# A change to a kernel

A Trainium2 kernel in raw Bass. Each change is traced through the code before it is run; then its result is given, and at the end why.

## The inputs

From the reference program:

~~~python
D_MODEL = 1024
BATCH = 1
SEQ = 256
DEPTH = 2
CHUNK = 64
CONV_CH = 512
CONV_WIDTH = 3
GLA_HEADS = 4
GLA_DK = 64
GLA_DV = 128
GLA_KW = GLA_HEADS * GLA_DK
GLA_VW = GLA_HEADS * GLA_DV
GATE_RANK = 16
GATE_NORMALIZER = 16.0
GATE_LOG_MIN = -1.0
MIX_WIDTH = CONV_CH + GLA_VW
IN_WIDTH = 3 * CONV_CH + 2 * GLA_KW + 2 * GLA_VW + GATE_RANK
IN_SPLITS = (
    CONV_CH,
    2 * CONV_CH,
    3 * CONV_CH,
    3 * CONV_CH + GLA_KW,
    3 * CONV_CH + 2 * GLA_KW,
    3 * CONV_CH + 2 * GLA_KW + GLA_VW,
    3 * CONV_CH + 2 * GLA_KW + 2 * GLA_VW,
)
D_FF = 2816
N_EXPERTS = 8
TOP_K = 2
D_FF_EXPERT = 2816
N_DENSE = (DEPTH + 1) // 2
N_MOE = DEPTH // 2
DEEPNORM_ALPHA = (2.0 * DEPTH) ** 0.25
DEEPNORM_BETA = (8.0 * DEPTH) ** -0.25
LN_EPS = 1e-5
RMS_EPS = 1e-6
N_A = DEPTH // 2
N_B = DEPTH - N_A
PLE_DIM = 256
FOX_HEADS = 16
FOX_HEAD_DIM = D_MODEL // FOX_HEADS
FOX_IN = 3 * D_MODEL + FOX_HEADS
FOX_GATE_BIAS = 3.0
MLA_HEADS = 16
QK_NOPE_DIM = 128
BLOCK_Q = 128
def setup_inputs(seed=0):
    out = dict(first_inputs(seed))
    for name, value in second_inputs(seed + 1).items():
        if name != "x":
            out[name + "_2"] = value
    return out
def setup_inputs(seed=0):
    import zlib
    import numpy as np
    out = dict(_drawn_inputs(seed))
    spreads = {}
    factors = {'gk_b': 8.0,
     'gla_norm_w': 5.828,
     'ple_b_gate_2': 8.0,
     'fox_b_f_2': 44.576,
     'mla_q_norm_2': 8.0,
     'kv_norm_2': 8.0}
    for name, (base, spread) in spreads.items():
        noise = np.random.default_rng([zlib.crc32(name.encode()), seed]).standard_normal(out[name].shape)
        drawn = base * np.exp(spread * noise) if base else spread * noise
        out[name] = __import__('jax').numpy.asarray(drawn.astype(out[name].dtype))
    for name, factor in factors.items():
        out[name] = (out[name] * factor).astype(out[name].dtype)
    return out
~~~

## The kernel

This version passes the check below. Parts that the changes do not touch are left out, as marked.

~~~python
from contextlib import ExitStack
from functools import partial
import numpy as np
import concourse.bass as bass
from concourse import mybir
F32 = mybir.dt.float32
F32R = mybir.dt.float32r
U32 = mybir.dt.uint32
ALU = mybir.AluOpType
ACT = mybir.ActivationFunctionType
AX = mybir.AxisListType
P = 128
S = 256
T = S // P
D = 1024
# ... lines 16 to 35 left out
EXPERTS = 8
# ... lines 37 to 56 left out
RING = 6
# ... lines 58 to 121 left out
    half = ROPE // 2
# ... lines 123 to 159 left out
        new.free, new.src = self.free + e.get("free", 0), self.src + e.get("src", 0)
# ... lines 161 to 163 left out
def stages():
    plan = [("start", 0), ("ada", 0)]
# ... lines 166 to 183 left out
def build(nc, I, out):
    plan = stages()
    tallies = [Tally()]
    for kind, _ in plan:
        tallies.append(tallies[-1].after(kind))
    steps = [(kind, arg, t, plan[max(i - 1, 0)][0]) for i, ((kind, arg), t) in enumerate(zip(plan, tallies))]
    def woven(i):
        kinds = [plan[j][0] if j < len(plan) else None for j in range(i, i + 4)]
        if kinds[0] == "ln" and kinds[1] == "trs8":
            return i + 1
        if kinds[0] == "ln" and kinds[1:3] == ["mod", "trs8"]:
# ... lines 195 to 200 stand in the diff
    def split_in_tail(i):
        return plan[i][0] == "ffn" and plan[i + 2][0] == "trs8" and plan[i + 3][0] in ("fox", "ple")
    def split_early(i):
        kind, _, n, _ = steps[i + 1]
        if kind in ("gla", "fox", "out1", "out2", "ple", "ffn"):
            return kind, n
        return None, None
    with ExitStack() as ctx:
        def sb(name, cols, dt=F32, rows=P):
            return ctx.enter_context(nc.sbuf_tensor(name, [rows, cols], dt))
        def sem(name):
            return ctx.enter_context(nc.semaphore(name))
        G = ctx.enter_context(nc.psum_tensor("G", [P, 2, 512], F32))
        TB = ctx.enter_context(nc.psum_tensor("TB", [P, 2, 512], F32))
        A = ctx.enter_context(nc.psum_tensor("A", [P, 4, 512], F32))
# ... lines 216 to 225 left out
        small = sb("small", 296)
# ... lines 227 to 230 left out
        crowded = sb("crowded", 1, U32)
# ... lines 232 to 237 left out
        def split_tensor(name, cols, at):
# ... lines 239 to 241 left out
        pick = split_tensor("pick", 2 * S, pack_at)
# ... lines 243 to 252 left out
        l_hi = [sb(f"l_hi{j}", 1024, F32R) for j in range(2)]
        l_lo = [sb(f"l_lo{j}", 1024, F32R) for j in range(2)]
# ... lines 255 to 264 left out
        def C(name):
            a, b = CONST_COLS[name]
            return con[:, a:b]
# ... lines 268 to 279 left out
        src = area(4096, T, D)
# ... lines 281 to 340 left out
        dec = small[:, 52:60].rearrange("p (t a c) -> p t a c", t=T, a=2)
        condT = small[:, 60:68]
        one = small[0:1, 68:69]
        c_row = hbuf[0:1, :]
        nmax = small[:, 76:78]
        rsum = small[:, 80:112].rearrange("p (t h) -> p t h", t=T)
        rinv = small[:, 112:144].rearrange("p (t h) -> p t h", t=T)
        logit = small[:, 144:160].rearrange("p (t e) -> p t e", t=T)
# ... lines 349 to 354 stand in the diff
        idxf = small[:, 184:200].rearrange("p (t e) -> p t e", t=T)
        route = small[:, 200:216].rearrange("p (t e) -> p t e", t=T)
        rtmp = small[:, 216:232].rearrange("p (t e) -> p t e", t=T)
        slotid = rtmp
        slot_w = small[:, 248:250]
        member = small[:, 232:248].rearrange("p (t e) -> p t e", t=T)
        amax = small[:, 256:272].rearrange("p (i h) -> p i h", i=PROBS)
# ... lines 362 to 366 left out
        acc_free = sem("acc_free")
        down_used = sem("down_used")
        act_ready = sem("act_ready")
        dve_ready = sem("dve_ready")
        pool_ready = sem("pool_ready")
        src_ready = sem("src_ready")
        dve_step = sem("dve_step")
# ... lines 374 to 443 left out
        moe_lo = sem("moe_hidden_lo_ready")
        moe_packed = sem("moe_packed_out_ready")
# ... lines 446 to 451 stand in the diff
        moe_back = sem("moe_put_back_ready")
        moe_picked = sem("moe_pick_ready")
        moe_gathered = sem("moe_gathered")
        moe_u_hi = sem("moe_u_hi_ready")
        moe_u_lo = sem("moe_u_lo_ready")
        moe_cleared = sem("moe_sum_cleared")
        moe_src_hi = sem("moe_src_hi_ready")
        moe_src_lo = sem("moe_src_lo_ready")
# ... lines 460 to 499 left out
        def linear_bank(c, b):
            return (TB if c % 2 else G)[:, b, :]
        def gla_bank(c, b):
# ... lines 503 to 508 stand in the diff
            return divmod(i, groups)
        def bank_filled(vcols):
# ... lines 511 to 524 left out
        def _(sp):
# ... lines 526 to 693 left out
        def _(pe):
# ... lines 695 to 705 left out
            def mm(o, lhsT, rhs, start, stop):
                return nc.tensor.matmul(o, lhsT, rhs, start=start, stop=stop, skip_group_check=True)
            def tok(t):
                return slice(t * P, (t + 1) * P)
# ... lines 710 to 766 left out
            def keep_clock(count, bank, cols=512):
                for _ in range(count):
                    mm(bank[:, 0:cols], ident, con[:, 0:cols], True, True)
# ... lines 770 to 905 left out
            def run_dense(n, second_half, latent):
# ... lines 907 to 952 left out
                def down_product(j, c):
                    if j == 0:
                        pe.wait_ge(acc_free, n.free)
# ... lines 956 to 1007 left out
            def run_packed(n):
# ... lines 1009 to 1032 left out
                def turn(p, e, u):
# ... lines 1034 to 1039 left out
                    for f in range(unit_chunks(u)):
                        last = nc.tensor.transpose(TB[:, unit % 2, tok(f)], gated[:, unit % 2, tok(f)], ident)
                    last.then_inc(moe_turned, 1)
                def turn_picks(p):
                    for e in range(2):
                        for t in range(T):
                            last = nc.tensor.transpose(TB[:, 1, tok(2 * e + t)],
                                                       pick[:, t * S + e * P:t * S + e * P + P].bitcast(F32), ident)
                    last.then_inc(moe_back_turned, 1)
# ... lines 1049 to 1058 stand in the diff
                    pe.wait_ge(moe_packed, 2 * p + e + 1)
                    pe.wait_ge(moe_packed_lo, 2 * p + e + 1)
                    if t and bank == 2 * e:
                        pe.wait_ge(moe_added, 2 * (2 * p + e) + 1)
                    for half in range(2):
                        cols = slice(half * 512, half * 512 + 512)
                        back = put_back[:, e * S + t * P:e * S + t * P + P]
                        mm(A[:, bank + half, :], back, packed_hi[:, cols], True, False)
                        last = mm(A[:, bank + half, :], back, packed_lo[:, cols], False, True)
                    last.then_inc(moe_scattered, 1)
                def gather(p, j):
                    if j == 0:
                        pe.wait_ge(moe_picked, p + 1)
# ... lines 1072 to 1092 stand in the diff
                        up_piece(p, "gate", e, u, q, 0)
                def ups(p, e, u):
                    unit = p * 2 * UNITS + e * UNITS + u
                    if unit:
# ... lines 1097 to 1112 stand in the diff
                            if u in (1, 2) and (p or e):
                                scatter(*((p, 0) if e else (p - 1, 1)), u - 1, 0 if e else 2)
                            if e == 0 and u == 3:
# ... lines 1116 to 1214 left out
            for index, (kind, arg, n, before) in enumerate(steps):
# ... lines 1216 to 1234 left out
                elif kind == "tr8":
# ... lines 1236 to 1240 left out
                    for t in range(T):
                        keep_clock(fill[t], G[:, 1, :])
                        pe.wait_ge(src_ready, n.src - T + t + 1)
# ... lines 1244 to 1287 left out
                elif kind == "gla":
# ... lines 1289 to 1310 left out
                    def running_sums(t):
                        if t:
                            pe.wait_ge(gla_dec_ready, arg + 1)
                        bank = A[:, 1 - t, :]
                        mm(bank[:, 0:KW], C("cum"), gk[:, t, :], True, True)
                        mm(bank[:, KW:2 * KW], C("suffix"), gk[:, t, :], True, True).then_inc(gla_cum, 1)
# ... lines 1317 to 1343 left out
                    def heads_out(t):
                        pe.wait_ge(gla_state, 2 * arg + t + 1)
                        bank = A[:, 1 - t, :]
# ... lines 1347 to 1358 left out
                    def conv_sum(t):
# ... lines 1360 to 1366 left out
                        mm(o, C("shift2"), proj[:, t, C_H:C_H + CONV], False, True).then_inc(gla_conv, 1)
# ... lines 1368 to 1398 left out
                    if n.free:
                        pe.wait_ge(acc_free, n.free)
                    low_product()
                    linear(n, 6, uhv, ulv, 2, open_banks(n), gla_bank, g_done, True, between=between)
                elif kind in ("out1", "out2"):
                    pe.wait_ge(t_evac, n.tg)
                    pe.wait_ge(acc_free, n.free)
# ... lines 1406 to 1419 left out
                elif kind == "moe":
                    pe.wait_ge(t_evac, n.tg)
                    pe.wait_ge(dve_ready, n.dve)
# ... lines 1423 to 1426 left out
                    with pe.Else():
                        pe.wait_ge(acc_free, n.free)
                        pe.drain().then_inc(moe_used, RING)
                        with pe.Fori(0, PAIRS) as i:
                            run_all(n, i)
                elif kind == "router":
# ... lines 1433 to 1435 left out
                    for k in range(KD):
                        cols = slice(k * EXPERTS, (k + 1) * EXPERTS)
                        last = mm3(G[0:EXPERTS, n.g % 2, 0:S], rout_hi[:, cols], rout_lo[:, cols], uhv[:, k, :], ulv[:, k, :],
                                   k == 0, k == KD - 1)
                    last.then_inc(g_done, 1)
                    pe.wait_ge(g_read, n.g + 1)
                    for t in range(T):
# ... lines 1443 to 1448 stand in the diff
                        open_g(g)
                        last = mm(G[:, g % 2, 0:EXPERTS], C("tri"), member[:, t, :], True, t == 0)
                        if t:
                            mm(G[:, g % 2, 0:EXPERTS], ones, member[:, 0, :], False, True)
# ... lines 1453 to 1458 stand in the diff
                    wv = slot(n.w, KD, KVLORA + ROPE)
                    pe.wait_ge(acc_free, n.free)
# ... lines 1461 to 1464 left out
                elif kind == "kvturn":
                    pe.wait_ge(dve_ready, steps[KV_AT][2].dve + 3)
                    transposes(n.tg, [ckv[:, t, tok(k)] for k in range(2) for t in range(T)])
                    transposes(n.tg + 1, [krd[:, t, :] for t in range(T)])
                elif kind == "fox":
                    pe.wait_ge(t_evac, n.tg)
                    def gate_products(c, q):
                        if (c, q) == (1, 3):
                            pe.wait_ge(gate_lo_ready, 1)
                            pe.wait_ge(s_attn, 64)
                            pe.wait_ge(acc_free, n.free)
# ... lines 1476 to 1483 left out
                        if (c, q) == (3, 3):
                            pe.wait_ge(dve_ready, n.dve + 2)
# ... lines 1486 to 1499 left out
                elif kind == "mla":
# ... lines 1501 to 1503 left out
                    pe.wait_ge(acc_free, n.free)
# ... lines 1505 to 1522 left out
                    pe.wait_ge(dve_ready, n.dve + 3)
# ... lines 1524 to 1532 left out
                elif kind == "ple":
# ... lines 1534 to 1538 left out
                    pe.wait_ge(acc_free, n.free)
# ... lines 1540 to 1548 left out
        def _(act):
# ... lines 1550 to 1552 left out
            def link(ins):
                step[0] += 1
                ins.then_inc(act_step, 1)
                act.wait_ge(act_step, step[0])
            def evac(tg, dst, cols=4 * P, rows=P, func=ACT.Copy, scale=1.0):
                act.wait_ge(t_done, tg + 1)
                nc.scalar.activation(flat(dst), TB[0:rows, tg % 2, 0:cols], func, scale=scale).then_inc(t_evac, 1)
            def log_gate(g, dst, cols):
# ... lines 1561 to 1563 left out
                nc.scalar.activation(dst, dst, ACT.Ln, bias=1.0).then_inc(act_ready, 1)
            def sum_squares(g, t, h, cols, junk, signal):
                ins = nc.scalar.activation(junk, G[:, g % 2, h * cols:(h + 1) * cols], ACT.Square,
                                           accum_out=ssq[:, t, h:h + 1])
                if signal:
                    ins.then_inc(act_ready, 1)
            def attention(tg0, max0):
                for i in range(GROUPS + 2):
                    if i >= 2:
                        evac(tg0 + i - 2, pbT[:, i % 2])
                    if i < GROUPS:
# ... lines 1575 to 1581 left out
                        last.then_inc(act_ready, 1)
# ... lines 1583 to 1598 left out
            def gather_rows(group, bank):
# ... lines 1600 to 1602 left out
                nc.scalar.activation(ada_rows[:, :], bank, ACT.Copy).then_inc(ada_rows_ready, 1)
            def rounder(n, past, third_free, by_tile=False):
                def piece(j, c, q):
# ... lines 1606 to 1628 left out
                    nc.scalar.activation(to[:, :], raw, ACT.Copy).then_inc(hi_ready, 1)
                return piece
            def run_packed(n, next_piece):
                def round_piece(p, at):
                    raw, full, _, _ = raw_piece(n, at)
                    loaded, per_pair = raw_loads(at)
                    act.wait_ge(full, p * per_pair + loaded)
                    nc.scalar.activation(w_hi[at % RING][:, :], raw, ACT.Copy).then_inc(hi_ready, 1)
                def silu(p, e, u, bank, cols):
# ... lines 1638 to 1640 left out
                    nc.scalar.activation(sg[:, 0:cols], G[:, bank, 0:cols], ACT.Silu).then_inc(moe_silu, 1)
                def turned(p, e, u):
# ... lines 1643 to 1645 left out
                    nc.scalar.activation(hth[:, 0:cols], TB[:, unit % 2, 0:cols], ACT.Copy).then_inc(moe_hi, 1)
                def back(p):
# ... lines 1648 to 1650 left out
                    nc.scalar.activation(put_back[:, :], TB[:, 1, :], ACT.Copy) \
                        .then_inc(moe_back, 1)
                def outputs(p, e):
                    if p or e:
                        act.wait_ge(moe_scattered, 2 * (2 * p + e))
                    nc.scalar.activation(packed_hi[:, :], A[:, 2 * e:2 * e + 2, :].rearrange("p h c -> p (h c)"), ACT.Copy) \
                        .then_inc(moe_packed, 1)
# ... lines 1658 to 1664 stand in the diff
                    act.wait_ge(moe_used, p * PAIR + at + 1)
                    if kind == "gate" and q == 3:
                        silu(p, e, u, 0, WCOLS)
# ... lines 1668 to 1701 left out
            def run_all(n, i):
                def round_piece(at):
                    raw, full, _, _ = raw_piece(n, at)
# ... lines 1705 to 1707 left out
                    nc.scalar.activation(w_hi[at % RING][:, :], raw, ACT.Copy).then_inc(hi_ready, 1)
                def behind(at):
# ... lines 1710 to 1712 left out
                    act.wait_ge(moe_used, i * PAIR + (at + 1 + RING))
# ... lines 1714 to 1734 left out
            def run_dense(n, tail):
                piece = dense_rounder(n)
                def silu(c, t):
                    act.wait_ge(g_done, c * 2 + (n.g + t + 1))
                    nc.scalar.activation(sgt[:, t, :], G[:, t, 0:FU], ACT.Silu).then_inc(act_ready, 1)
                def turned(j, c):
                    act.wait_ge(t_done, c + (n.tg + 1))
                    nc.scalar.activation(hth[:, :], TB[:, (n.tg + j) % 2, :], ACT.Copy).then_inc(act_ready, 1)
                def turned_tile(t):
# ... lines 1744 to 1746 left out
                    nc.scalar.activation(hth[:, :].rearrange("p (f s) -> p f s", f=2)[at],
                                         TB[:, tg % 2, :].rearrange("p (f s) -> p f s", f=2)[at], ACT.Copy) \
                        .then_inc(act_ready, 1)
# ... lines 1750 to 1777 left out
            def read_bank(g, dst, cols):
                act.wait_ge(g_done, g + 1)
                nc.scalar.activation(flat(dst), G[:, g % 2, 0:cols], ACT.Copy).then_inc(g_read, 1)
# ... lines 1781 to 1788 left out
            for index, (kind, arg, n, before) in enumerate(steps):
                if kind == "start":
                    act.wait_ge(c_turned, 1)
                    nc.scalar.activation(condT, TB[:, 0, 0:KD], ACT.Silu).then_inc(cond_ready, 1)
# ... lines 1793 to 1834 left out
                elif kind == "gla":
# ... lines 1836 to 1841 left out
                    def exponentials(t):
                        act.wait_ge(gla_cum, T * arg + t + 1)
                        bank = A[:, 1 - t, :]
# ... lines 1845 to 1953 left out
        def _(pool):
# ... lines 1955 to 1985 left out
            def link(ins):
                steps_done[0] += 1
                ins.then_inc(pool_step, 1)
                pool.wait_ge(pool_step, steps_done[0])
# ... lines 1990 to 2009 left out
            for index, (kind, arg, n, _) in enumerate(steps):
# ... lines 2011 to 2014 left out
                elif kind == "ln":
# ... lines 2016 to 2019 left out
                    pool.wait_ge(src_ready, n.src + (4 if folded else 2))
# ... lines 2021 to 2039 left out
        def _(dve):
            V = nc.vector
            step = [0]
            def link(ins):
                step[0] += 1
                ins.then_inc(dve_step, 1)
                dve.wait_ge(dve_step, step[0])
# ... lines 2047 to 2052 left out
            def log_sigmoid(g, scratch, cols, a):
                dve.wait_ge(act_ready, a)
                V.scalar_tensor_tensor(out=scratch, in0=G[:, g % 2, 0:cols], scalar=0.0, in1=scratch,
                                       op0=ALU.min, op1=ALU.subtract).then_inc(g_read, 1)
                dve.wait_ge(g_read, g + 1)
            def mean_eps(t, width, size, a):
                dve.wait_ge(act_ready, a)
                V.tensor_scalar(ve[:, t, 0:width], ssq[:, t, 0:width], 1.0 / size, RMS_EPS,
                                ALU.mult, ALU.add).then_inc(dve_ready, 1)
# ... lines 2062 to 2069 left out
            def attention(n, g0, tg0, max0, fox):
                banks = bank_filled(FOX_D if fox else VH)
                mask = con[:, CONST_COLS["open"][0]:CONST_COLS["causal"][1]]
                for i in range(GROUPS + 4):
                    if i < GROUPS:
# ... lines 2075 to 2080 left out
                        bank = G[:, (g0 + i) % 2].rearrange("p (h s) -> p h s", h=len(heads))
                        shut = (mask if t else C("causal")).unsqueeze(1).to_broadcast([P, len(heads), cols])
                        if fox:
                            V.tensor_tensor(part, bank, shut, ALU.add).then_inc(g_read, 1)
                        else:
                            V.scalar_tensor_tensor(out=part, in0=bank, scalar=float((NOPE + ROPE) ** -0.5), in1=shut,
                                                   op0=ALU.mult, op1=ALU.add).then_inc(g_read, 1)
# ... lines 2088 to 2093 left out
                dve.wait_ge(acc_free, n.free + len(banks))
            def weighted(n, at, t, b, fox):
# ... lines 2096 to 2099 left out
                V.tensor_tensor((src if fox else src2)[:, t, b * 512:(b + 1) * 512].rearrange("p (h d) -> p h d", h=size),
                                A[:, 2 * t + b if fox else b, :].rearrange("p (h d) -> p h d", h=size),
                                rinv[:, t, heads].unsqueeze(2).to_broadcast([P, size, width]), ALU.mult) \
                    .then_inc(acc_free, 1)
            def linear_rest(n, c, q, slots=range(6)):
                at = q % 2
                dve.wait_ge(hi_ready, n.lo + 4 * c + q + 1)
                V.tensor_tensor(l_lo[at][:, :], wide[(n.w + slots[c]) % RW][:, q * 1024:(q + 1) * 1024],
                                l_hi[at][:, :].bitcast(F32), ALU.subtract).then_inc(lo_ready, 1)
            def add_rows(l, group, banks, js=range(4)):
                for j in js:
# ... lines 2111 to 2114 left out
                    V.tensor_tensor(dst, banks[j % len(banks)], dst, ALU.add).then_inc(ada_read, 1)
# ... lines 2116 to 2126 left out
            def resters(n, units, past, by_tile=False):
                def piece(j, c, q):
# ... lines 2129 to 2134 left out
                        count = down_pieces(c, q - 4, units)
                        if by_tile and j == units - 1:
                            to = q - 4
# ... lines 2138 to 2143 stand in the diff
                    V.scalar_tensor_tensor(out=xt, in0=xt, scalar=mv[:, t, 0:1], in1=lnp[:, 0:D],
                                           op0=ALU.subtract, op1=ALU.mult).then_inc(x_centred, 1)
                else:
                    dve.wait_ge(x_centred, T * layer + t + 1)
                    V.scalar_tensor_tensor(out=xt, in0=xt, scalar=rstd[:, t, 0:1], in1=lnp[:, D:2 * D],
                                           op0=ALU.mult, op1=ALU.add).then_inc(x_ready, 1)
            def run_packed(n, next_rest, norm):
                def rest(p, at):
                    dve.wait_ge(hi_ready, n.lo + p * PAIR + at + 1)
                    V.tensor_tensor(w_lo[at % RING][:, :], raw_piece(n, at)[0], w_hi[at % RING][:, :].bitcast(F32),
                                    ALU.subtract).then_inc(lo_ready, 1)
# ... lines 2155 to 2159 left out
                def turned(p, e, u):
# ... lines 2161 to 2163 left out
                    V.tensor_tensor(htl[:, 0:cols], TB[:, unit % 2, 0:cols], hth[:, 0:cols].bitcast(F32),
                                    ALU.subtract).then_inc(moe_lo, 1)
                def add(p, e, t, bank):
# ... lines 2167 to 2171 left out
                    else:
                        V.tensor_tensor(moe_sum[:, t, :], moe_sum[:, t, :], acc, ALU.add).then_inc(moe_added, 1)
                def picks(p):
                    for e in range(2):
                        col = 2 * p + e
                        for t in range(T):
                            last = V.tensor_scalar(pick[:, t * S + e * P:t * S + e * P + P], C("slots"),
                                                   slotid[:, t, col:col + 1], None, ALU.is_equal)
                    last.then_inc(moe_picked, 1)
                def slot_weights(p):
# ... lines 2182 to 2188 stand in the diff
                    V.tensor_tensor(packed_lo[:, :], A[:, 2 * e:2 * e + 2, :].rearrange("p h c -> p (h c)"),
                                    packed_hi[:, :].bitcast(F32), ALU.subtract).then_inc(moe_packed_lo, 1)
# ... lines 2191 to 2197 stand in the diff
                    if kind == "gate" and q == 3 and unit_before(e, u):
                        turned(p, *unit_before(e, u))
                    if kind == "up" and q == 1 and u in (1, 2) and (p or e):
                        add(*((p, 0) if e else (p - 1, 1)), u - 1, 0 if e else 2)
# ... lines 2202 to 2209 left out
                    if kind == "both" and q == 3:
                        product(p, e, u, G[:, 1, FU:2 * FU], FU)
                        if e and p < PAIRS - 1:
                            gathered(p + 1, 0)
                            slot_weights(p + 1)
                    if kind == "down" and e == 1 and u == UNITS - 2:
                        if q == 1:
                            turned(p, 1, UNITS - 1)
                        if q < 3 and p < PAIRS - 1:
                            gathered(p + 1, q + 1)
# ... lines 2220 to 2238 stand in the diff
                            next_rest(0, 0, q)
                    behind(PAIRS - 1, at)
                next_rest(0, 0, 3)
                def last_add(t):
                    add(PAIRS - 1, 1, t, 2 - 2 * t)
                    dve.wait_ge(moe_added, 4 * PAIRS - 1 + t)
                norm(last_add)
            def run_all(n, i):
                def rest(at):
                    dve.wait_ge(hi_ready, i * PAIR + (n.lo + at + 1))
                    V.tensor_tensor(w_lo[at % RING][:, :], raw_piece(n, at)[0], w_hi[at % RING][:, :].bitcast(F32),
                                    ALU.subtract).then_inc(lo_ready, 1)
# ... lines 2251 to 2263 left out
                def behind(at):
# ... lines 2265 to 2267 left out
                    dve.wait_ge(moe_used, i * PAIR + (at + 1 + RING))
# ... lines 2269 to 2287 left out
            def run_dense(n, tail, after_first, dense):
                piece = resters(n, NU, 0, True)
                def product(c, t):
                    dve.wait_ge(act_ready, c * 3 + (n.act + t + 1))
                    V.tensor_tensor(hid[:, 0, t, :], sgt[:, t, :], G[:, t, FU:2 * FU], ALU.mult).then_inc(g_read, 1)
                def turned(j, c):
                    dve.wait_ge(act_ready, c * 3 + (n.act + 3))
                    V.tensor_tensor(htl[:, :], TB[:, (n.tg + j) % 2, :], hth[:, :].bitcast(F32), ALU.subtract) \
                        .then_inc(t_evac, 1)
                def turned_tile(t):
                    tg = n.tg + NU - 1 + t
                    dve.wait_ge(act_ready, n.act + 3 * NU + t)
                    at = (slice(None), slice(None), slice(t * P, (t + 1) * P))
                    V.tensor_tensor(htl[:, :].rearrange("p (f s) -> p f s", f=2)[at],
                                    TB[:, tg % 2, :].rearrange("p (f s) -> p f s", f=2)[at],
                                    hth[:, :].rearrange("p (f s) -> p f s", f=2)[at].bitcast(F32),
                                    ALU.subtract).then_inc(t_evac, 1)
# ... lines 2305 to 2346 left out
            def lower_half(kind, n, i, groups, before=None):
# ... lines 2348 to 2351 left out
                dve.wait_ge(act_ready, n.act + i + 1)
                V.tensor_tensor(lo[at], TB[:, (n.tg + i) % 2, :].rearrange("p (k s) -> p k s", k=4),
                                hi[at].bitcast(F32), ALU.subtract).then_inc(t_evac, 1)
            def modulate(t, row):
                link(V.scalar_tensor_tensor(out=src[:, t, :], in0=mod[:, row + 1, :], scalar=1.0, in1=x[:, t, :],
                                            op0=ALU.add, op1=ALU.mult))
                V.tensor_tensor(src[:, t, :], src[:, t, :], mod[:, row, :], ALU.add).then_inc(src_ready, 1)
            def folded(n, t, row):
# ... lines 2360 to 2363 left out
                V.scalar_tensor_tensor(out=src[:, t, :], in0=src[:, t, :], scalar=rstd[:, t, 0:1], in1=mod[:, row, :],
                                       op0=ALU.mult, op1=ALU.add).then_inc(src_ready, 2)
# ... lines 2366 to 2394 left out
                V.tensor_scalar(ve[:, t, 0:1], mv[:, t, 1:2], (4.0 if arg[0] == "half" else 1.0) * LN_EPS, None,
                                ALU.add).then_inc(dve_ready, 1)
# ... lines 2397 to 2461 left out
            for index, (kind, arg, n, before) in enumerate(steps):
# ... lines 2463 to 2476 left out
                elif kind == "gla":
# ... lines 2478 to 2492 left out
                    def masked(f):
                        dve.wait_ge(gla_scores, 2 * arg + f + 1)
                        V.tensor_tensor(stm[:, f], A[:, f, :].rearrange("p (h i) -> p h i", h=HEADS),
                                        C("cum").unsqueeze(1).to_broadcast([P, HEADS, P]), ALU.mult).then_inc(gla_masked, 1)
# ... lines 2497 to 2511 left out
                    def mean_square(t):
                        dve.wait_ge(gla_squares, T * arg + t + 1)
                        V.tensor_scalar(ve[:, t, 0:HEADS], ssq[:, t, 0:HEADS], 1.0 / DV, RMS_EPS,
                                        ALU.mult, ALU.add).then_inc(dve_ready, 1)
# ... lines 2516 to 2603 left out
                elif kind == "ln":
                    for t in range(T):
# ... lines 2606 to 2608 left out
                        if t:
                            V.tensor_copy(nmax[0:1, 0:1], mv[0:1, 0, 0:1]).then_inc(acc_free, 1)
# ... lines 2611 to 2613 left out
                    dve.wait_ge(src_ready, n.src + 2)
# ... lines 2615 to 2617 left out
                elif kind == "moe":
                    dve.wait_ge(dve_ready, n.dve)
                    full = dve.value_load(crowded[0:1, 0:1], min_val=0, max_val=1)
                    next_rest = resters(steps[index + 3][2], NU, 0, True)
                    norm = partial(woven_norm, index + 1, steps[index + 1][1], steps[index + 1][2], "moe")
                    linked = step[0]
                    with dve.If(full == 0):
# ... lines 2625 to 2630 stand in the diff
                            late_norm(1, part // 2, part % 2)
                        with dve.Fori(0, PAIRS) as i:
# ... lines 2633 to 2636 left out
                elif kind in ("out1", "out2"):
# ... lines 2638 to 2643 left out
                    for p in range(2, 4 * chunks):
# ... lines 2645 to 2647 left out
                        V.tensor_tensor(lo[:, :], wide[(n.w + c) % RW][:, q * 1024:(q + 1) * 1024], hi[:, :].bitcast(F32),
                                        ALU.subtract).then_inc(lo_ready, 1)
                        if arg[0] == "w_out":
                            between(c, q)
                elif kind in ("trs8", "trs16"):
                    groups = 4 if kind == "trs16" else 2
                    if index not in tied:
# ... lines 2655 to 2657 left out
                                if before == "kvdown":
                                    early_rest(index, 1)
                            lower_half(kind, n, i, groups, before)
# ... lines 2661 to 2670 stand in the diff
                    V.tensor_copy(small[:, 144:160], G[:, (n.g + 1) % 2, 0:T * EXPERTS]).then_inc(g_read, 1)
                    dve.wait_ge(g_read, n.g + 2)
                    V.max(top8[:, 0, :], logit[:, 0, :])
                    link(V.max(top8[:, 1, :], logit[:, 1, :]))
                    V.tensor_tensor(gap, top8[:, :, 1], top8[:, :, 0], ALU.subtract).then_inc(dve_ready, 1)
                    V.max_index(idx8[:, 0:8], top8[:, 0, :], logit[:, 0, :])
                    link(V.max_index(idx8[:, 8:16], top8[:, 1, :], logit[:, 1, :]))
                    link(V.tensor_copy(small[:, 184:200], idx8[:, :]))
                    for t in range(T):
                        last = V.tensor_scalar(rtmp[:, t, :], C("experts"), idxf[:, t, 1:2], None, ALU.is_equal)
                    link(last)
                    for t in range(T):
                        last = V.scalar_tensor_tensor(out=member[:, t, :], in0=C("experts"), scalar=idxf[:, t, 0:1],
# ... lines 2684 to 2710 stand in the diff
                            at = 4 * c + 2 * b
                            return V.tensor_scalar(flat(fqT[:, at:at + 2, :]), linear_bank(c, b), FOX_D ** -0.5, None,
                                                   ALU.mult)
# ... lines 2714 to 2721 left out
                    def gate_terms(c, q):
                        if (c, q) == (3, 1):
                            dve.wait_ge(act_ready, n.act + 1)
                            for t in range(T):
                                V.scalar_tensor_tensor(out=fls[:, t, :], in0=A[:, t, 0:FOX_H], scalar=0.0, in1=flt[:, t, :],
                                                       op0=ALU.min, op1=ALU.subtract).then_inc(dve_ready, 1)
                    V.memset(ncT, 0.0).then_inc(gate_cleared, 1)
                    dve.wait_ge(gate_hi_ready, 1)
                    V.tensor_tensor(fgate_lo[:, :], fgate_raw, fgate_hi[:, :].bitcast(F32), ALU.subtract).then_inc(gate_lo_ready, 1)
# ... lines 2731 to 2734 left out
                elif kind == "mla":
# ... lines 2736 to 2756 left out
                    V.tensor_copy(nmax[0:1, 0:1], rstd[0:1, 0, 0:1]).then_inc(dve_ready, 1)
# ... lines 2758 to 2784 left out
~~~

## The check

Each version is built for the chip and then run in the instruction-level simulator with its race detector on. The run must end, and the outputs must be finite and agree with the reference within bounds. A version can fail by a data race, a semaphore race, a deadlock, NaN or inf, wrong values, a read of memory that it has not written, or a refusal by the build. The simulator fills memory that was never written with NaN and refuses most reads of bytes that still belong to an earlier tile. The race detector takes semaphore waits and drains, with what follows from them, as order. Queue order serves between TensorE's matmuls and transposes, except in the row-tile case below; on another engine it does not order a compute instruction's write after an earlier compute instruction's read, whatever the distance. It also counts as data races, when nothing orders them, two engines on one PSUM bank and 32-partition quadrant, reads included; two matmuls from different row tiles of one tiling mode into one bank and quadrant; and two Pool instructions in which different Q7 cores both read or both write the same 16 partitions, the cores being counted from each operand's start partition. A wait on an engine's compute instruction covers its earlier compute instructions. Most reads of SBUF or PSUM bytes last written under another tensor's name are refused, padding included.

## Change 1, to the kernel above

~~~diff
--- before.py
+++ after.py
@@ -195,6 +195,7 @@
             return i + 2
         return None
     KV_AT = [kind for kind, _ in plan].index("kvdown")
+    MOE_AT = [kind for kind, _ in plan].index("moe")
     tied = {woven(i): i for i in range(len(plan)) if woven(i)}
     def late_half(i):
         return i in tied and plan[i + 1][0] in ("ffn", "ple")
@@ -349,6 +350,7 @@
         logit_T = hbuf[0:EXPERTS, 0:S]
         top8 = small[:, 160:176].rearrange("p (t e) -> p t e", t=T)
         gap = small[:, 176:178]
+        fullest = small[:, 272:273]
         e2 = small[:, 178:180]
         w1 = small[:, 180:182]
         w2 = small[:, 182:184]
@@ -446,6 +448,7 @@
         moe_scattered = sem("moe_scattered")
         moe_added = sem("moe_added")
         moe_packed_lo = sem("moe_packed_out_lo_ready")
+        moe_routed = sem("moe_routing_weights_ready")
         moe_slot_sum = sem("moe_slot_weights_summed")
         moe_slot_w = sem("moe_slot_weights_ready")
         moe_back_turned = sem("moe_put_back_turned")
@@ -503,6 +506,8 @@
             return (G if c % 2 else TB)[:, b, :]
         def ada_loads(l, i):
             return 10 * l + i // RD + 1
+        def gather_bank(j):
+            return 2 * (j % 2)
         def turn_order(i, groups, before):
             if before == "gla":
                 return i % T, groups - 1 - i // T
@@ -1049,10 +1054,13 @@
                 def slot_weights(p):
                     if p:
                         pe.wait_ge(moe_silu, p * 2 * UNITS - 1)
+                    else:
+                        pe.wait_ge(moe_routed, 1)
+                    bank = G[:, 0, :] if p else TB[:, 1, :]
                     for e in range(2):
                         for t in range(T):
                             col = 2 * p + e
-                            last = mm(G[:, 0, e:e + 1], pick[:, t * S + e * P:t * S + e * P + P].bitcast(F32),
+                            last = mm(bank[:, e:e + 1], pick[:, t * S + e * P:t * S + e * P + P].bitcast(F32),
                                       route[:, t, col:col + 1], t == 0, t == 1)
                     last.then_inc(moe_slot_sum, 1)
                 def scatter(p, e, t, bank):
@@ -1072,21 +1080,25 @@
                         if p:
                             pe.wait_ge(moe_added, 2 * (2 * p - 1))
                     for half, evacuated, at in ((l_hi, moe_u_hi, 0), (l_lo, moe_u_lo, 1)):
-                        if p or j:
-                            pe.wait_ge(evacuated, 4 * p + j)
+                        if p or j >= 2:
+                            pe.wait_ge(evacuated, 4 * p + (j if p else j - 1))
+                        if p == 0 and j == 0 and at:
+                            pe.wait_ge(moe_src_lo, T)
+                        bank = at if p else gather_bank(j) + at
                         for cc in range(2):
                             for t in range(T):
-                                last = mm(A[:, at, cc * S:(cc + 1) * S], half[t][:, tok(2 * j + cc)],
+                                last = mm(A[:, bank, cc * S:(cc + 1) * S], half[t][:, tok(2 * j + cc)],
                                           pick[:, t * S:(t + 1) * S], t == 0, t == 1)
                         last.then_inc(moe_gathered, 1)
-                    if j == 0:
+                    if j == 0 and p:
                         slot_weights(p)
                 def gates(p, e, u):
                     unit = p * 2 * UNITS + e * UNITS + u
                     if e == 0 and u == 0:
                         pe.wait_ge(moe_u_hi, 4 * (p + 1))
                         pe.wait_ge(moe_u_lo, 4 * (p + 1))
-                        pe.wait_ge(moe_slot_w, p + 1)
+                        if p:
+                            pe.wait_ge(moe_slot_w, p + 1)
                     if unit:
                         pe.wait_ge(moe_silu, unit)
                     for q in range(4):
@@ -1097,16 +1109,15 @@
                         pe.wait_ge(moe_product, unit)
                     for q in range(4):
                         up_piece(p, "up", e, u, q, 1)
-                pe.wait_ge(acc_free, n.free)
-                keep_clock(6, A[:, 3, :])
                 pe.wait_ge(moe_src_hi, T)
-                pe.wait_ge(moe_src_lo, T)
                 for j in range(4):
                     gather(0, j)
                 for p in range(PAIRS):
                     for e in range(2):
                         for u in range(UNITS - 1):
                             gates(p, e, u)
+                            if (p, e, u) == (0, 0, 0):
+                                slot_weights(0)
                             before = unit_before(e, u)
                             if before:
                                 turn(p, *before)
@@ -1443,6 +1454,8 @@
                         last = nc.tensor.transpose(G[:, (n.g + 1) % 2, t * EXPERTS:(t + 1) * EXPERTS], logit_T[:, tok(t)],
                                                    ident[0:EXPERTS, 0:EXPERTS])
                     last.then_inc(g_done, 1)
+                    pe.wait_ge(acc_free, n.free)
+                    keep_clock(2, A[:, 3, :])
                     pe.wait_ge(dve_ready, n.dve + 2)
                     for t in range(T):
                         g = n.g + 2 + t
@@ -1453,6 +1466,7 @@
                             mm(G[:, g % 2, EXPERTS:2 * EXPERTS], ones, member[:, 0, :], True, False)
                             last = mm(G[:, g % 2, EXPERTS:2 * EXPERTS], ones, member[:, 1, :], False, True)
                         last.then_inc(g_done, 1)
+                    keep_clock(2, A[:, 3, :])
                 elif kind == "kvdown":
                     pe.wait_ge(t_evac, n.tg)
                     wide_ready(n.w)
@@ -1658,7 +1672,8 @@
                 def gathered(p, j):
                     act.wait_ge(moe_gathered, 8 * p + 2 * j + 1)
                     nc.scalar.activation(uh[:, :].rearrange("p (e k s) -> p k e s", e=2, k=KD)[:, 2 * j:2 * j + 2],
-                                         A[:, 0, :].rearrange("p (k e s) -> p k e s", k=2, e=2), ACT.Copy) \
+                                         A[:, 0 if p else gather_bank(j), :].rearrange("p (k e s) -> p k e s", k=2, e=2),
+                                         ACT.Copy) \
                         .then_inc(moe_u_hi, 1)
                 def behind(p, at):
                     kind, e, u, q = PIECES[at]
@@ -2138,6 +2153,24 @@
                     dve.wait_ge(hi_ready, past * 6 + count + n.lo)
                     V.tensor_tensor(w_lo[to][:, :], raw, w_hi[to][:, :].bitcast(F32), ALU.subtract).then_inc(lo_ready, 1)
                 return piece
+            def source_low(t):
+                dve.wait_ge(moe_src_hi, t + 1)
+                V.tensor_tensor(l_lo[t][:, :], src[:, t, :], l_hi[t][:, :].bitcast(F32), ALU.subtract) \
+                    .then_inc(moe_src_lo, 1)
+            def route_weights(n):
+                scratch = rsum[:, :, 0:EXPERTS]
+                dve.wait_ge(act_ready, n.act + 1)
+                link(V.tensor_scalar(w1, e2, 1.0, None, ALU.add))
+                link(V.reciprocal(w1, w1))
+                link(V.tensor_tensor(w2, e2, w1, ALU.mult))
+                for t in range(T):
+                    V.tensor_scalar(scratch[:, t, :], C("experts"), idxf[:, t, 0:1], w1[:, t:t + 1], ALU.is_equal, ALU.mult)
+                    link(V.tensor_scalar(route[:, t, :], C("experts"), idxf[:, t, 1:2], w2[:, t:t + 1],
+                                         ALU.is_equal, ALU.mult))
+                for t in range(T):
+                    last = V.tensor_tensor(route[:, t, :], route[:, t, :], scratch[:, t, :], ALU.add)
+                last.then_inc(moe_routed, 1)
+                dve.wait_ge(moe_routed, 1)
             def late_norm(layer, t, half):
                 xt = x[:, t, :]
                 if half == 0:
@@ -2182,7 +2215,7 @@
                     dve.wait_ge(moe_slot_sum, p + 1)
                     if p:
                         dve.wait_ge(moe_product, p * 2 * UNITS)
-                    V.tensor_copy(slot_w, G[:, 0, 0:2]).then_inc(moe_slot_w, 1)
+                    V.tensor_copy(slot_w, G[:, 0, 0:2] if p else TB[:, 1, 0:2]).then_inc(moe_slot_w, 1)
                     dve.wait_ge(moe_slot_w, p + 1)
                 def output_low(p, e):
                     dve.wait_ge(moe_packed, 2 * p + e + 1)
@@ -2191,7 +2224,8 @@
                 def gathered(p, j):
                     dve.wait_ge(moe_gathered, 8 * p + 2 * j + 2)
                     V.tensor_copy(ul[:, :].rearrange("p (e k s) -> p k e s", e=2, k=KD)[:, 2 * j:2 * j + 2],
-                                  A[:, 1, :].rearrange("p (k e s) -> p k e s", k=2, e=2)).then_inc(moe_u_lo, 1)
+                                  A[:, 1 if p else gather_bank(j) + 1, :].rearrange("p (k e s) -> p k e s", k=2, e=2)) \
+                        .then_inc(moe_u_lo, 1)
                 def behind(p, at):
                     kind, e, u, q = PIECES[at]
                     dve.wait_ge(moe_used, p * PAIR + at + 1)
@@ -2220,19 +2254,25 @@
                     if kind == "down" and u == UNITS - 1 and q == 1:
                         output_low(p, e)
                 picks(0)
-                for q in range(2):
-                    rest(0, q)
-                for j in range(4):
-                    gathered(0, j)
-                    if j == 0:
-                        slot_weights(0)
+                source_low(1)
+                rest(0, 0)
+                gathered(0, 0)
+                gathered(0, 1)
+                rest(0, 1)
+                gathered(0, 2)
+                gathered(0, 3)
+                for at in (2, 3):
+                    rest(0, at)
+                route_weights(steps[MOE_AT - 1][2])
                 for p in range(PAIRS):
                     for at in range(PAIR):
-                        if p == 0 and at < 2:
+                        if p == 0 and at < 4:
                             continue
                         if p or at >= RING:
                             behind(p - 1 if at < RING else p, (at - RING) % PAIR)
                         rest(p, at)
+                        if p == 0 and at == RING - 1:
+                            slot_weights(0)
                 for at in range(PAIR - RING, PAIR):
                     if at == PAIR - 1:
                         for q in range(3):
@@ -2625,6 +2665,7 @@
                         run_packed(n, next_rest, norm)
                     step[0] = linked
                     with dve.Else():
+                        route_weights(steps[index - 1][2])
                         V.memset(moe_sum, 0.0).then_inc(moe_cleared, 1)
                         dve.wait_ge(moe_cleared, 1)
                         for part in range(4):
@@ -2661,10 +2702,6 @@
                         if before != "kvdown":
                             early_rest(index, 1)
                 elif kind == "router":
-                    def source_low(t):
-                        dve.wait_ge(moe_src_hi, t + 1)
-                        V.tensor_tensor(l_lo[t][:, :], src[:, t, :], l_hi[t][:, :].bitcast(F32), ALU.subtract) \
-                            .then_inc(moe_src_lo, 1)
                     dve.wait_ge(g_done, n.g + 1)
                     V.tensor_copy(logit_T, G[0:EXPERTS, n.g % 2, 0:S]).then_inc(g_read, 1)
                     dve.wait_ge(g_done, n.g + 2)
@@ -2684,27 +2721,16 @@
                                                       in1=rtmp[:, t, :], op0=ALU.is_equal, op1=ALU.add)
                     last.then_inc(dve_ready, 1)
                     source_low(0)
-                    dve.wait_ge(act_ready, n.act + 1)
-                    link(V.tensor_scalar(w1, e2, 1.0, None, ALU.add))
-                    link(V.reciprocal(w1, w1))
-                    link(V.tensor_tensor(w2, e2, w1, ALU.mult))
-                    source_low(1)
                     dve.wait_ge(dve_ready, n.dve + 2)
-                    for t in range(T):
-                        link(V.tensor_scalar(rtmp[:, t, :], C("experts"), idxf[:, t, 0:1], w1[:, t:t + 1],
-                                             ALU.is_equal, ALU.mult))
-                        link(V.tensor_scalar(route[:, t, :], C("experts"), idxf[:, t, 1:2], w2[:, t:t + 1],
-                                             ALU.is_equal, ALU.mult))
-                        link(V.tensor_tensor(route[:, t, :], route[:, t, :], rtmp[:, t, :], ALU.add))
                     for t in range(T):
                         g = n.g + 2 + t
                         dve.wait_ge(g_done, g + 1)
                         link(V.tensor_tensor(slotid[:, t, :], G[:, g % 2, 0:EXPERTS], member[:, t, :], ALU.mult))
                         if t:
-                            link(V.tensor_reduce(gap[:, 0:1], G[:, g % 2, EXPERTS:2 * EXPERTS], AX.X, ALU.max))
+                            link(V.tensor_reduce(fullest, G[:, g % 2, EXPERTS:2 * EXPERTS], AX.X, ALU.max))
                         link(V.tensor_scalar(slotid[:, t, :], slotid[:, t, :], -1.0, None, ALU.add))
                         V.tensor_copy(nmax[0:1, 0:1], G[0:1, g % 2, 0:1]).then_inc(g_read, 1)
-                    V.tensor_scalar(crowded[:, :], gap[:, 0:1], float(P), None, ALU.is_gt).then_inc(dve_ready, 1)
+                    V.tensor_scalar(crowded[:, :], fullest, float(P), None, ALU.is_gt).then_inc(dve_ready, 1)
                 elif kind == "fox":
                     def read_out(c, b):
                         if c < 2:
~~~

### Trace

1. The diff, in order.
   - `MOE_AT` is the plan index of the MoE step.
   - `fullest` is `small[:, 272:273]`.
   - Semaphore `moe_routed` is new.
   - `gather_bank(j)` gives 0, 2, 0, 2.
   - PE `slot_weights(0)` waits `moe_routed` and writes TB bank 1 instead of G bank 0. It moves from inside `gather` to after `gates(0,0,0)`.
   - PE gathers of pair 0 use A banks 0/1 and 2/3 with looser waits. The `moe_src_lo` wait moves between the hi and lo halves. The `moe_slot_w` wait is dropped for p=0.
   - The `acc_free` wait and six clock matmuls leave the packed start. The router gets `acc_free` and 2+2 clock matmuls on A bank 3.
   - The ACT and DVE evacuations follow the banks.
   - DVE `source_low` and `route_weights` become helpers, with scratch in `rsum`. The DVE start of `run_packed` is reordered.
   - The Else branch gets `route_weights`. The router loses `source_low(1)` and the route arithmetic, and its reduction goes to `fullest`.

2. Gathers for pair 0.
   - j=0 waits `moe_picked` 1, writes bank 0 (`moe_gathered` 1), waits `moe_src_lo` 2, then writes bank 1 (2).
   - j=1 has no evacuation wait and writes banks 2 and 3 (3, 4).
   - j=2 waits `evacuated` >= 0+2-1 = 1 and writes bank 0, whose j=0 reader is evacuation number 1.
   - j=3 waits 2 and writes bank 2, read by evacuation 2.
   - ACT waits 2j+1 and reads bank 0,2,0,2. DVE waits 2j+2 and reads bank 1,3,1,3.
   - Every write has its reader's count before it, and the two readers stay on different banks from each other.

3. Pair 1 and later: `bank = at`, and the wait is `4 * p + j`, the old value. For p=1, j=0 it is 4, so all four evacuations of pair 0 are done. Before the downs of pair 0 can write A banks 0 to 3, `gates(0,0,0)` waits `moe_u_hi` 4 and `moe_u_lo` 4. That closes banks 2 and 3 too, which the gathers newly use.

4. Does PE touch A too early, now that the packed branch has no `acc_free` wait? The router waits `acc_free` at its own `n.free`, earlier in the PE queue. The printed DVE router code increments only `g_read`, `dve_ready` and `moe_src_lo`, so no new A reader appears between router and MoE. Whether `Tally` adds `free` for the router is left out, but no router line shown would match it. The ln step raises `acc_free` before the router on DVE, so the wait is no deadlock. The clock matmuls write bank 3; the first gather into it is a later TensorE instruction, for which queue order serves.

5. Slot weights of pair 0.
   - DVE order: picks, source_low(1), rest 0, gathered 0, 1, rest 1, gathered 2, 3, rest 2, 3, route_weights, rest 4, 5, `slot_weights(0)`.
   - PE order: gathers, `gates(0,0,0)` with pieces 0..3, then `slot_weights(0)` waiting `moe_routed` 1.
   - Pieces 0..3 have their low halves before the DVE blocks on `moe_slot_sum` 1, and `moe_routed` precedes that too.
   - PE then completes without needing piece 6. No cycle arises.
   - If ACT rounds piece 1 after some gathers, those depend on DVE only through `moe_u_lo` 1 and 2, both raised before `rest(0, 1)`.

6. Is TB bank 1 free for those four matmuls? PE enters MoE after `t_evac` n.tg, so earlier TB readers are done. The next TB bank 1 writer is the turn of unit 1 or `turn_picks`. The DVE copy waits on itself through `moe_slot_w`, and later `moe_product` increments follow it. The line guarding `turn` is left out, but a turn reads `gated`, which products write after that copy. Each column pair opens with `t == 0` as start and closes at t=1 before the next column opens, so the bit clearing of `first_mm` described in the Trainium skill's PSUM page hurts no open sum.

7. G bank 0: the first gate matmul no longer waits for slot weights. Its previous readers are router reads, and PE waits `dve_ready` n.dve at MoE start, set by the last router DVE instruction. The slot copy no longer reads G for p=0. For p>0 both sides keep G and their waits.

8. `slot_w` reader: the first product comes in `behind` well after at=5, and the copy carries `dve.wait_ge(moe_slot_w, p + 1)`. For p=1, `slot_weights(1)` waits `moe_product` before overwriting.

9. `route_weights`.
   - It waits `act_ready` n.act+1 for `e2`; the three w1/w2 operations are linked.
   - In each t, the scratch write is followed by a linked route write, whose wait covers the earlier instruction.
   - The two adds end in `moe_routed`, which is waited.
   - Both pointer scalars are fp32. Scratch is `small[:, 80:112]` as 2 by 16, columns 0..7, so both t fit.
   - `rsum` belongs to attention; its readers there are DVE's own, and no printed MoE line reads it.
   - The call uses `steps[MOE_AT - 1][2]`, and Else uses `steps[index - 1][2]`. With one MoE layer these are the same tally. It is the router's if the router directly precedes, which the MoE wait structure suggests but the plan lines are left out.

10. Link counts: `linked = step[0]`, the packed branch runs, then `step[0] = linked` and Else runs. `route_weights` links 3+2=5 times. Both branches gain 5, so if their totals matched before they match now.

11. `gap`: ACT forms `e2` from it after the first `dve_ready`. The router no longer waits `act_ready` before the load reduction, so writing `gap` would race; `fullest` avoids that. Columns 272 onwards follow `amax` (ends 272) and lie inside 296. Lines 362 to 366 could name them; unseen. The reduce is linked, a further link follows, then the comparison reads it.

12. `rtmp` and `slotid` share bytes. Member reads `rtmp`, increments `dve_ready` to n.dve+2, and DVE waits that before writing `slotid`. Nothing else now uses `rtmp`, so picks read clean slots.

13. Late `source_low(1)`: could `src` or `l_hi[1]` be overwritten first? `picks(0)` now precedes it and writes `pick`, placed at `pack_at`, whose location is left out. `src` is an area view and `l_hi` its own tensor, so no printed overlap. PE gates, and everything ACT derives from them, follow the `moe_src_lo` T wait. In Else the second increment is missing, but no printed Else line waits on it. DMA waits in SP are unseen.

14. Low ring slots 2 and 3 are still written after `gathered(0, 3)`, and slots 0 and 1 had no gather order before either. `uh` and `ul` are written after `moe_gathered`, a TensorE increment later than the router's products reading them.

15. Weighing: the riskiest new access is the pair 0 gather reusing A banks 0 and 2, closed by `pe.wait_ge(evacuated, 4 * p + (j if p else j - 1))`. Next is the TB bank 1 sum, closed by the `moe_slot_w` wait ahead of the products. What stays open is placement in unseen lines (column 272, `pack_at`, SP waits). The forecast is a clean run with unchanged values.

Verdict before the run: it passes the check (chance of passing: 80 in 100).

### Result

The version passed the check.

## Why change 1 passed

A near version failed with a data race:

~~~text
RaceCondition: Single-core race (core 0)
WRITE(small) without proper synchronization with prior op READ(small) which is Activation instruction #245, but this WRITE is only synchronized with Activation instructions through #243.
Prior Instruction I-15398 : ACT Activation wait:S[dve_ready]>=11 out=[dt.float32@small_set+178:[[296, 128], [1, 2]]] in=[dt.float32@small_set+176:[[296, 128], [1, 2]], 0, 1, 0] func=ActivationFunctionType.Exp  update:S[act_ready]++1
Current Instruction I-20397 : DVE TensorReduce wait:S[dve_step]>=51 out=[dt.float32@small_set+176:[[296, 128], [1, 1]]] in=[dt.float32@G_set+520:[[1024, 128], [1, 8]]] op=AluOpType.max axis=AxisListType.X  update:S[dve_step]++1
~~~

From that version to this one:

~~~diff
--- before.py
+++ after.py
@@ -351,4 +351,5 @@
         top8 = small[:, 160:176].rearrange("p (t e) -> p t e", t=T)
         gap = small[:, 176:178]
+        fullest = small[:, 272:273]
         e2 = small[:, 178:180]
         w1 = small[:, 180:182]
@@ -2727,8 +2728,8 @@
                         link(V.tensor_tensor(slotid[:, t, :], G[:, g % 2, 0:EXPERTS], member[:, t, :], ALU.mult))
                         if t:
-                            link(V.tensor_reduce(gap[:, 0:1], G[:, g % 2, EXPERTS:2 * EXPERTS], AX.X, ALU.max))
+                            link(V.tensor_reduce(fullest, G[:, g % 2, EXPERTS:2 * EXPERTS], AX.X, ALU.max))
                         link(V.tensor_scalar(slotid[:, t, :], slotid[:, t, :], -1.0, None, ALU.add))
                         V.tensor_copy(nmax[0:1, 0:1], G[0:1, g % 2, 0:1]).then_inc(g_read, 1)
-                    V.tensor_scalar(crowded[:, :], gap[:, 0:1], float(P), None, ALU.is_gt).then_inc(dve_ready, 1)
+                    V.tensor_scalar(crowded[:, :], fullest, float(P), None, ALU.is_gt).then_inc(dve_ready, 1)
                 elif kind == "fox":
                     def read_out(c, b):
~~~

The version most easily breaks at the reduction of the crowding count, which must not overwrite `gap` while ScalarE still reads it. ScalarE forms `e2` from `gap`; before the change the router's `dve.wait_ge(act_ready, n.act + 1)` stood ahead of the reduction and covered that read. The change moves this wait into `route_weights`, which is called only in the MoE step, after the reduction. `link(V.tensor_reduce(fullest, ...))` now writes `small[:, 272:273]`, and `crowded` is computed from `fullest`, so `gap` keeps its value for the Exp.

The near version had the same move of the wait but reduced into `gap[:, 0:1]`. Its message names that pair: Activation instruction #245, I-15398, Exp, reads `small_set+176` and updates `act_ready`; I-20397, DVE TensorReduce, writes `small_set+176` and waits only on `dve_step`, with Activation covered through #243. The differing lines change exactly that destination and its reader.

The deciding rule is the check's: semaphore waits and drains, with what follows from them, are taken as order, and the DVE's own `dve_step` says nothing of ScalarE. The skill's overview likewise calls unsynchronised access to one memory a real hazard. The near fault's effect on values is not run.

On a chip. No chip run of this version is shown, and a pass in the simulator leaves that open.

The trace in hindsight. Step 11 decided it: it named the lost `act_ready` wait, the race on `gap` and the cure by `fullest`, as the near message confirms.
Step 4, "increments only `g_read`, `dve_ready` and `moe_src_lo`": the router's `link` calls also increment `dve_step`; `acc_free` is still absent.
Step 5, "depend on DVE only through `moe_u_lo` 1 and 2": the gathers also wait `moe_picked` 1 and `moe_src_lo` 2; both are raised by `picks(0)` and `source_low(1)`, ahead of `rest(0, 1)`, so no cycle follows.
Steps 4, 6, 9, 11 and 13 rested partly on left-out lines: the tally, the guard in `turn`, the plan, the names near column 272, `pack_at` and the SP waits. The pass settles these for the simulated run only.

To carry over. When a change moves a block holding a cross-engine wait to a later step, list the writes left behind that the wait used to cover, and check that none overwrites bytes the other engine may still be reading.
